# A change to a kernel

A Trainium2 kernel in Tile. Each change is traced through the code before it is run; then its result is given, and at the end why.

## The inputs

From the reference program:

~~~python
D_MODEL = 2048
BATCH = 1
SEQ = 512
DEPTH = 1
HEAD_DIM = 64
Q_BLOCK = 128
RMS_EPS = 1e-6
MASK_VALUE = -1e30
ALIBI_MAX_EXP = 8.0
FOX_HEADS = 7
NSA_HEADS = 8
NSA_KV_GROUPS = 2
NSA_CMP_LEN = 32
NSA_CMP_STRIDE = 16
NSA_SEL_BLOCK = 64
NSA_TOP_N = 16
NSA_WINDOW = 512
NSA_FORCE_SCORE = 1e4
DIL_CONFIGS = ((128, 1), (512, 4), (2048, 16))
DIL_HEADS_PER_GROUP = 3
DIL_HEADS = DIL_HEADS_PER_GROUP * len(DIL_CONFIGS)
DIFF_HEADS = 4
DIFF_QK_DIM = 64
DIFF_V_DIM = 2 * DIFF_QK_DIM
MIX_WIDTH = (FOX_HEADS + NSA_HEADS + DIL_HEADS) * HEAD_DIM + DIFF_HEADS * DIFF_V_DIM
D_FF = ((8 * D_MODEL + 3 * 256 - 1) // (3 * 256)) * 256
NSA_KV = NSA_KV_GROUPS * HEAD_DIM
N_IN = sum(w for _, w in IN_SPLITS)
kernel_name = 'hybrid_parallel_head_decoder'
_drawn_inputs = setup_inputs
def setup_inputs(seed: int = 0) -> dict:
    key = jax.random.key(seed)
    ks = jax.random.split(key, 18)
    D = D_MODEL
    def nrm(k, shape, scale):
        return jax.random.normal(k, shape, jnp.float32) * scale
    return {
        'x': nrm(ks[0], (BATCH, SEQ, D), 1.0),
        'c': nrm(ks[1], (BATCH, D), 1.0),
        'ada_w': nrm(ks[2], (DEPTH, D, 6 * D), 0.5 * D ** -0.5),
        'ada_b': nrm(ks[3], (DEPTH, 6 * D), 0.02),
        'norm_mix_g': 1.0 + nrm(ks[4], (DEPTH, D), 0.02),
        'norm_ffn_g': 1.0 + nrm(ks[5], (DEPTH, D), 0.02),
        'w_in': nrm(ks[6], (DEPTH, D, N_IN), D ** -0.5),
        'fox_f_bias': 3.0 + nrm(ks[7], (DEPTH, FOX_HEADS), 0.5),
        'nsa_cmp_w1': nrm(ks[8], (DEPTH, 2, NSA_CMP_LEN * HEAD_DIM, HEAD_DIM), (NSA_CMP_LEN * HEAD_DIM) ** -0.5),
        'nsa_cmp_w2': nrm(ks[9], (DEPTH, 2, HEAD_DIM, HEAD_DIM), 1.5 * HEAD_DIM ** -0.5),
        'nsa_cmp_pos': nrm(ks[10], (DEPTH, 2, NSA_CMP_LEN, HEAD_DIM), 0.1),
        'diff_lambda': nrm(ks[11], (DEPTH, 4, DIFF_QK_DIM), 0.1),
        'diff_subln_g': 1.0 + nrm(ks[12], (DEPTH, DIFF_V_DIM), 0.02),
        'w_out': nrm(ks[13], (DEPTH, MIX_WIDTH, D), MIX_WIDTH ** -0.5),
        'ffn_w_gate': nrm(ks[14], (DEPTH, D, D_FF), D ** -0.5),
        'ffn_w_up': nrm(ks[15], (DEPTH, D, D_FF), D ** -0.5),
        'ffn_w_down': nrm(ks[16], (DEPTH, D_FF, D), D_FF ** -0.5),
        'final_norm_g': 1.0 + nrm(ks[17], (D,), 0.02),
    }
def setup_inputs(seed=0):
    import zlib
    import numpy as np
    out = dict(_drawn_inputs(seed))
    spreads = {}
    factors = {'norm_mix_g': 8.0,
     'norm_ffn_g': 8.0,
     'fox_f_bias': 3.723,
     'nsa_cmp_pos': 8.0,
     'diff_lambda': 4.813,
     'diff_subln_g': 42.997,
     'final_norm_g': 8.208}
    for name, (base, spread) in spreads.items():
        noise = np.random.default_rng([zlib.crc32(name.encode()), seed]).standard_normal(out[name].shape)
        drawn = base * np.exp(spread * noise) if base else spread * noise
        out[name] = __import__('jax').numpy.asarray(drawn.astype(out[name].dtype))
    for name, factor in factors.items():
        out[name] = (out[name] * factor).astype(out[name].dtype)
    return out
~~~

## The kernel

This version passes the check below. Parts that the changes do not touch are left out, as marked.

~~~python
import math
from collections import deque
from contextlib import ExitStack
import numpy as np
import concourse.bass as bass
import concourse.tile as tile
from concourse import mybir
from concourse._compat import with_exitstack
from concourse.masks import make_identity
F32 = mybir.dt.float32
F32R = mybir.dt.float32r
AF = mybir.ActivationFunctionType
OP = mybir.AluOpType
AX = mybir.AxisListType
S, D, DFF, NIN = 512, 2048, 5632, 5919
KT = D // 128
TB = S // 128
HD = 64
# ... lines 19 to 21 left out
FOX_Q, FOX_K, FOX_V, FOX_F = 0, 448, 896, 1344
NSA_Q, CMP_K, GATE = 1351, 1863, 2631
DIL_Q, DIL_K, DIL_V = 2655, 3231, 3807
DIFF_Q, DIFF_K, DIFF_V = 4383, 4895, 5407
NSA_SLOPE = [float(np.float32(2.0 ** (-8.0 * h / 8))) for h in range(1, 9)]
DIL_SLOPE = [float(np.float32(2.0 ** (-8.0 * h / 9))) for h in range(1, 10)]
DIFF_SLOPE = [float(np.float32(2.0 ** (-8.0 * h / 4))) for h in range(1, 5)]
LAM_INIT = 0.8 - 0.6 * math.exp(-0.0)
class Stream:
# ... lines 31 to 33 left out
        self.rb, self.sb = raw_bufs, split_bufs
    def add(self, nk, ncol, parts, views=None, patch=None, use=None, keep=False):
        self.items.append(dict(nk=nk, ncol=ncol, parts=parts, views=views, patch=patch, use=use, keep=keep))
    def load(self, n):
        nc = self.nc
        while self.loaded < min(n, len(self.items)):
            it = self.items[self.loaded]
            raw = self.pool.tile([128, 512], F32, name="wraw", tag="wraw", bufs=self.rb)
            for r0, src in it.get("rows", ()):
                nc.sync.dma_start(raw[r0:r0 + 64], src)
            dst = raw[:, 0:it["nk"] * it["ncol"]].rearrange("p (k c) -> p k c", k=it["nk"])
# ... lines 45 to 91 left out
        self.split_lo(q)
        self.split_hi(p)
# ... lines 94 to 109 stand in the diff
        if not self.active:
            return False
        try:
            self.credit -= next(self.active[self.at][0])
            self.at += 1
        except StopIteration:
            self.ended.add(self.active.pop(self.at)[1])
# ... lines 117 to 128 stand in the diff
        while n not in self.ended and self.step():
            pass
# ... lines 131 to 136 stand in the diff
for _i, _ch in enumerate(FFN_CHUNKS):
    FFN_ORDER += [("gu", p) for p in _ch if _i == 0 or p != _ch[0]]
    if _i + 1 < len(FFN_CHUNKS):
        FFN_ORDER.append(("gu", FFN_CHUNKS[_i + 1][0]))
    FFN_ORDER.append(("down", [f for p in _ch for f in (2 * p, 2 * p + 1)], _i + 1 == len(FFN_CHUNKS)))
@with_exitstack
def block_kernel(ctx: ExitStack, tc: tile.TileContext, a, out):
    nc = tc.nc
    w_in, ada_w, ada_b = a["w_in"], a["ada_w"], a["ada_b"]
    x, c = a["x"], a["c"]
    ctx.enter_context(tc.manual_schedule())
    const = ctx.enter_context(tc.tile_pool(name="const", bufs=1))
    dram = ctx.enter_context(tc.tile_pool(name="dram", bufs=1, space=bass.MemoryType.DRAM))
    psum = ctx.enter_context(tc.tile_pool(name="psum", bufs=1, space=bass.MemoryType.PSUM))
    main = ctx.enter_context(tc.tile_pool(name="main", bufs=1))
    ms = Stream(nc, main, 6, 6)
    before_ffn = ctx.enter_context(ExitStack())
    qk_pool = before_ffn.enter_context(tc.tile_pool(name="qk", bufs=1))
    def bank(tag, bufs=1):
        return psum.tile([128, 512], F32, name="ps_" + tag, tag=tag, bufs=bufs)
    def acc_bank():
        return bank("acc", 3)
    def mm(o, l, r, start, stop):
        nc.tensor.matmul(o, l, r, start=start, stop=stop)
# ... lines 161 to 164 left out
    def rows(src, r0, nk, c0, ncol, ld):
        return bass.AP(tensor=src.tensor, offset=src.offset + r0 * ld + c0,
                       ap=[[ld, 128], [128 * ld, nk], [1, ncol]])
# ... lines 168 to 172 left out
    def qk_tile():
        return qk_pool.tile([128, S], F32, name="qk", tag="qk", bufs=QK_BUFS)
# ... lines 175 to 180 left out
    for _ in range(QK_BUFS):
# ... lines 182 to 213 left out
    pb = bank("pt", 2)
# ... lines 215 to 217 left out
    pb = bank("pt", 2)
# ... lines 219 to 239 left out
        pb = bank("pt", 2)
# ... lines 241 to 284 left out
    pb = bank("pt", 2)
# ... lines 286 to 291 left out
    uh = [None] * KT
    ul = [None] * KT
    def u_tiles(k):
        uh[k] = main.tile([128, S], F32R, name="uh", tag="uh", bufs=KT)
        ul[k] = main.tile([128, S], F32R, name="ul", tag="ul", bufs=KT)
# ... lines 297 to 300 left out
        nc.scalar.activation(uh[k], v, AF.Identity, bias=H[:, k:k + 1])
# ... lines 302 to 305 left out
        pb = bank("pv")
# ... lines 307 to 323 left out
        pb = bank("pv")
# ... lines 325 to 334 left out
    mixd = [dram.tile([128, S], F32, name=f"mixd{i}") for i in range(16)]
    cumd = dram.tile([8, S], F32, name="cumd")
    wdd = dram.tile([9, S], F32, name="wdd")
    G2 = {}
    mh, ml = [None] * 16, [None] * 16
    def ada_chunks():
        late = []
        def piece(sec, q, j, box):
            def use(raw):
                if j == 0:
                    box["acc"] = const.tile([128, 512], F32, name="aacc", tag="aacc", bufs=2)
# ... lines 346 to 370 left out
        for sec in (2, 3, 4, 5):
            for q in range(4):
                box = {}
                for j in range(16):
                    yield lambda sec=sec, q=q, j=j, box=box: ms.add(
# ... lines 376 to 380 left out
    def add_ada(n):
        for _ in range(n):
            f = next(ada_more, None)
            if f:
                f()
    def mix_use(k):
        def use(raw):
            mh[k] = main.tile([128, S], F32R, name="uh", tag="uh", bufs=KT)
            ml[k] = main.tile([128, S], F32R, name="ul", tag="ul", bufs=KT)
# ... lines 390 to 396 left out
    def mix_items(k):
        if 7 <= k < 12:
            r = (2 * k - 15, 2 * k - 14)
            ms.add(1, 512, [], use=mix_w.append, keep=True)
# ... lines 401 to 441 stand in the diff
        for chunk in FFN_ORDER:
            if chunk[0] == "gu":
                for k in range(KT):
                    ms.add(1, 512, [(0, 256, rows(a["ffn_w_gate"], 128 * k, 1, 256 * chunk[1], 256, DFF)),
                                    (256, 256, rows(a["ffn_w_up"], 128 * k, 1, 256 * chunk[1], 256, DFF))])
# ... lines 447 to 480 left out
    slot = [0]
# ... lines 482 to 488 left out
    for n, (s, k) in enumerate(order):
        if k in (0, 8):
            banks = start_banks()
        for i in range(7):
            if i in (0, 4):
                hi, lo, _, _ = ms.get()
# ... lines 495 to 514 left out
    att = att_stack.enter_context(tc.tile_pool(name="att", bufs=1))
    cmp_k, cmp_v, slc_k, slc_vT, win_k, win_vT, gfT = part[1]
    nsa_q, fox_q = part[2][0:4], part[2][4:7]
# ... lines 518 to 520 left out
    T0 = att.tile([128, 256], F32, name="T0")
# ... lines 522 to 524 left out
    T1 = att.tile([128, 128], F32, name="T1")
    iota(T1, [[32, 128]], 0, -32)
    keep(T1, [[-1, 128]], 0, 1, NEG)
    T2 = att.tile([128, 128], F32, name="T2")
# ... lines 529 to 531 left out
        nc.vector.tensor_scalar(T2[b, b], T1[b, b], 4.0, None, op0=OP.mult)
# ... lines 533 to 544 left out
    def att_tile(tag, bufs, shape=(128, 512)):
        return att.tile(list(shape), F32, name="at_" + tag, tag=tag, bufs=bufs)
    def v_tile():
        return att_tile("v", 8)
    def b_tile():
# ... lines 550 to 588 stand in the diff
            pb = bank("pt", 2)
            for j in range(n // 128):
                nc.tensor.transpose(pb[:, 128 * j:128 * j + 128], ps[i][:, 128 * j:128 * j + 128], ident)
# ... lines 592 to 624 stand in the diff
            if not done:
                done.append(1)
                f()
        return g
    G = att_tile("G", 1, (128, TB, 24))
    cq8 = att_tile("cq8", 1, (128, TB, 7))
    def gates():
        pb = bank("pt", 2)
        for i in range(TB):
# ... lines 634 to 640 stand in the diff
        e = att_tile("fz", 4, (128, TB, 7))
# ... lines 642 to 652 left out
        p = att_tile("fz", 4, (128, TB, 7))
        nc.vector.tensor_scalar(p, y2, 1.0 / 17, None, op0=OP.mult)
        for q in (15, 13, 11, 9, 7, 5, 3):
            nc.vector.scalar_tensor_tensor(p, p, 1.0 / q, y2, op0=OP.add, op1=OP.mult)
# ... lines 657 to 682 stand in the diff
    w1t = [[v_tile() for _ in range(2)] for _ in range(2)]
    tk2 = [v_tile() for _ in range(2)]
    w2t = att_tile("w2t", 1, (128, 64))
    w2d = att_tile("w2d", 1, (64, 128))
# ... lines 687 to 696 left out
    def compress():
        pb = bank("pt", 2)
        nc.tensor.transpose(pb[:, 0:32], cp, ident[0:32, 0:32])
        pos = att_tile("pos", 1, (128, 32))
        nc.vector.tensor_copy(pos, pb[:, 0:32])
        for s, src in enumerate((cmp_k, cmp_v)):
            for g in range(2):
# ... lines 704 to 716 stand in the diff
                   pos[:, 16 * s + j:16 * s + j + 1], j == 0, j == 15)
        xg = att_tile("xg", 3, (128, 64))
        th = att_tile("xg", 3, (128, 64))
        pc = att_tile("pc", 1, (128, 1))
# ... lines 721 to 728 left out
        g4 = att_tile("g4", 1, (128, 2, 4, 32))
        nc.vector.memset(g4, 0.0)
# ... lines 731 to 737 stand in the diff
        pb = bank("sc", 2)
# ... lines 739 to 748 stand in the diff
            for r in range(4):
# ... lines 750 to 755 left out
            p = att_tile("vt", 2)
            nc.vector.tensor_tensor(p, pb, bt.rearrange("p i a c -> p (i a c)"), OP.add)
            p3 = p.rearrange("p (r c) -> p r c", c=32)
            m = att_tile("cst", 6, (128, 16))
            nc.vector.tensor_reduce(m, p3, axis=AX.X, op=OP.max)
            nc.vector.tensor_tensor(p3, p3, m[:, :, None].to_broadcast([128, 16, 32]), OP.subtract)
# ... lines 762 to 768 stand in the diff
            nc.vector.tensor_reduce(z, p3, axis=AX.X, op=OP.add)
            nc.vector.reciprocal(z, z)
            z4 = z.rearrange("p (i a) -> p i a", i=TB)
# ... lines 772 to 790 stand in the diff
            for sl in slopes:
                t = b_tile()
                n = T.shape[-1]
                nc.gpsimd.tensor_scalar(t[:, 0:n], T, sl, None, op0=OP.mult)
                tiles.append(t)
        return tiles, prep_once(prep)
    def nsa_pair(t):
        tiles, prep = alibi([NSA_SLOPE[t], NSA_SLOPE[4 + t]], T8)
        pv = {}
        for i in range(TB):
# ... lines 801 to 888 stand in the diff
            pb = bank("pt", 2)
            for b in range(TB):
                nc.tensor.transpose(pb[0:3, 128 * b:128 * b + 128], src[:, 3 * g:3 * g + 3, b], ident)
            if g == 0:
                return pb[0:3], lambda t: t[0:3]
# ... lines 894 to 930 stand in the diff
            st = att_tile("st", 8, (128, 12))
            ps = []
# ... lines 933 to 973 stand in the diff
                jk = att_tile("jk", 1, (128, 128))
                nc.scalar.activation(jk, o[:, 128 * i:128 * i + 128], AF.Square, accum_out=ss[:, i:i + 1])
            rstd_of(ss, 128)
# ... lines 977 to 991 stand in the diff
    def weights_still(bk, rh, rl, ntile, done, ratio, want=None):
        k = 0
        while k < KT:
            if want:
                want(k)
            hi, lo, nk, ncol = ms.get()
            for kk in range(nk):
                for n in range(ntile):
                    b = slice(ncol * kk + 128 * n, ncol * kk + 128 * n + 128)
                    mm3(bk[n], hi[:, b], lo[:, b], rh[k], rl[k], k == 0, k == KT - 1)
                    if n == 0 and kk == 0:
                        ms.ahead()
                    if k == KT - 1:
                        done(n, bk[n])
                    pump.run(0.65 * ratio)
                k += 1
    def data_still(bk, lh, ll, ks, done, ratio):
        for n_, k in enumerate(ks):
            hi, lo, _, _ = ms.get()
            for t in range(TB):
                b = slice(128 * t, 128 * t + 128)
                mm3(bk[t], lh[k][:, b], ll[k][:, b], hi, lo, n_ == 0, n_ == len(ks) - 1)
                if t == 0:
                    ms.ahead()
# ... lines 1016 to 1105 stand in the diff
            if i not in mraw and (diff_end[i] in pump.ended or k >= 12 + i) and (i < 2 or i - 2 in mraw and mraw[i - 2] is None):
                pump.until(diff_end[i])
                t = att_tile("c", 2)
                nc.gpsimd.dma_start(t, mixd[12 + i])
                mraw[i] = (t, k)
            if mraw.get(i) and (k >= mraw[i][1] + 4 or k >= 12 + i - 2):
# ... lines 1112 to 1118 stand in the diff
    ffn = ctx.enter_context(tc.tile_pool(name="ffn", bufs=1))
    nat = ffn.tile([128, TB, D], F32, name="nat")
# ... lines 1121 to 1140 left out
    def out_done(d0):
        def done(n, pb):
            d = d0 + n
            nc.vector.scalar_tensor_tensor(hT[d], pb, G1[:, d:d + 1], hT[d], op0=OP.mult, op1=OP.add)
            if d == 0:
                nc.scalar.activation(sacc, hT[d], AF.Square)
            else:
                sq = ffn.tile([128, S], F32, name="tmp", tag="tmp", bufs=4)
                nc.scalar.activation(sq, hT[d], AF.Square)
                nc.vector.tensor_tensor(sacc, sacc, sq, OP.add)
# ... lines 1151 to 1153 left out
    for d0, nd in OUT_GROUPS[1:]:
        weights_still(next_four(), mh, ml, nd, out_done(d0), 0)
    pb = spare[0]()
# ... lines 1157 to 1163 left out
        pb = spare[0]()
# ... lines 1165 to 1174 left out
        def done(n, pb):
            if n < 2:
                return
            i = n - 2
            s = ffn.tile([128, S], F32, name="tmp", tag="tmp", bufs=4)
            nc.scalar.activation(s, bk[i], AF.Silu)
            nc.vector.tensor_tensor(s, s, pb, OP.mult)
            h = hid_pool[0].tile([128, S], F32R, name="hh", tag="hh", bufs=10)
            l = hid_pool[0].tile([128, S], F32R, name="hl", tag="hl", bufs=10)
            nc.scalar.copy(h, s)
            nc.vector.tensor_tensor(l, s, h.bitcast(F32), OP.subtract)
            hid[2 * p + i] = (h, l)
# ... lines 1187 to 1190 left out
        def done(t, pb):
            cs = slice(512 * dc, 512 * dc + 512)
            s = ffn.tile([128, S], F32, name="tmp", tag="tmp", bufs=4)
            nc.vector.tensor_tensor(s, pb, g2b[:, cs], OP.mult)
            nc.vector.tensor_tensor(nat[:, t, cs], nat[:, t, cs], s, OP.add)
            if last:
                j = ffn.tile([128, S], F32, name="tmp", tag="tmp", bufs=4)
                nc.scalar.activation(j, nat[:, t, cs], AF.Square, accum_out=fss[:, t, dc:dc + 1])
                nc.vector.tensor_tensor(nat[:, t, cs], nat[:, t, cs], gfb[:, cs], OP.mult)
                if dc == 3:
                    r = frs[:, t:t + 1]
                    nc.vector.tensor_reduce(r, fss[:, t, :], axis=AX.X, op=OP.add)
                    rstd_of(r, D)
                    for q in range(2):
                        c2 = slice(1024 * q, 1024 * q + 1024)
                        if q:
                            nc.scalar.activation(nat[:, t, c2], nat[:, t, c2], AF.Copy, scale=r)
                        else:
                            nc.vector.tensor_scalar(nat[:, t, c2], nat[:, t, c2], r, None, op0=OP.mult)
                        nc.sync.dma_start(out[0, 128 * t:128 * t + 128, c2], nat[:, t, c2])
        return done
    for step in FFN_ORDER:
        if step[0] == "gu":
            bk = next_four()
            done = gu_done(step[1], bk)
            if hid_pool[0] is None:
                kept = []
                weights_still(bk, uh, ul, 4, lambda n, pb: kept.append((n, pb)), 0.5)
                pump.drain()
# ... lines 1220 to 1246 left out
~~~

## The check

Each version is built for the chip and then run in the instruction-level simulator with its race detector on. The run must end, and the outputs must be finite and agree with the reference within bounds. A version can fail by a data race, a semaphore race, a deadlock, NaN or inf, wrong values, a read of memory that it has not written, or a refusal by the build. The simulator fills memory that was never written with NaN and refuses most reads of bytes that still belong to an earlier tile. Tile gives a tile its slot at its first write; tiles of one tag take their slots in the order in which the code first writes them, while other ready work may be reordered; a deadlock over slots is found when the kernel is built.

## Change 1, to the kernel above

~~~diff
--- before.py
+++ after.py
@@ -94,16 +94,16 @@
 class Pump:
     def __init__(self, width):
         self.width, self.waiting, self.active, self.at, self.credit = width, deque(), [], 0, 0.0
-        self.n, self.ended = 0, set()
-    def add(self, prep, unit):
+        self.n, self.ended = 0, {0}
+    def add(self, prep, unit, after=0):
         self.n += 1
-        self.waiting.append((prep, unit, self.n))
+        self.waiting.append((prep, unit, self.n, after))
         return self.n
     def step(self):
         if self.at >= len(self.active):
             self.at = 0
-            if len(self.active) < self.width and self.waiting:
-                prep, unit, n = self.waiting.popleft()
+            if len(self.active) < self.width and self.waiting and self.waiting[0][3] in self.ended:
+                prep, unit, n, _ = self.waiting.popleft()
                 if prep:
                     prep()
                 self.active.append((unit, n))
@@ -117,12 +117,12 @@
         return True
     def prepare(self, n):
         for i in range(min(n, len(self.waiting))):
-            prep, unit, k = self.waiting[i]
+            prep, unit, k, after = self.waiting[i]
             if prep:
                 prep()
-                self.waiting[i] = (None, unit, k)
-    def run(self, us):
-        self.credit = min(self.credit + us, 3.0)
+                self.waiting[i] = (None, unit, k, after)
+    def run(self, steps):
+        self.credit = min(self.credit + steps, 2.0)
         while self.credit > 0 and self.step():
             pass
     def until(self, n):
@@ -131,6 +131,14 @@
     def drain(self):
         while self.step():
             pass
+FOX_DIL = [("f0", "f1"), ("f2", "f3"), ("f4", "f5"), ("f6", "d2"), ("d0", "d1"), ("d3", "d4"), ("d6", "d7"), ("d5", "d8")]
+def _cols(which, head):
+    base = {"qf": FOX_Q, "kf": FOX_K, "vf": FOX_V, "qd": DIL_Q, "kd": DIL_K, "vd": DIL_V}[which + head[0]]
+    return (HD, base + HD * int(head[1]))
+PROJ = [([("k", 0), ("k", 1), ("k", 2)], [(384, FOX_K)]), ([("v", 0), ("v", 1), ("v", 2)], [(384, FOX_V)])]
+PROJ += [([("q", p), ("k", p), ("v", p)], [_cols(w, h) for w in "qkv" for h in FOX_DIL[p]]) for p in range(3, 8)]
+PROJ += [([("q", 8 + h), ("k", 8 + h), ("v", 8 + h)],
+          [(128, DIFF_Q + 128 * h), (128, DIFF_K + 128 * h), (128, DIFF_V + 128 * h)]) for h in range(4)]
 OUT_GROUPS = [(0, 3), (3, 3), (6, 3), (9, 3), (12, 4)]
 FFN_CHUNKS = [range(4 * i, min(4 * i + 4, DFF // 256)) for i in range(6)]
 FFN_ORDER = []
@@ -401,41 +409,22 @@
             ms.items[-1]["rows"] = [(64 * i, wdd[h:h + 1, :].to_broadcast([64, S])) for i, h in enumerate(r) if h >= 0]
         ms.add(1, 512, [(0, 512, mixd[k][:, None, :])], use=mix_use(k))
     def main_items():
-        def win(nk, parts):
-            w = sum(n for n, _ in parts)
-            for k in range(0, KT, nk):
+        n = 0
+        for names, cols in PROJ:
+            for k in range(KT):
                 c0, ps = 0, []
-                for n, c in parts:
-                    ps.append((c0, n, rows(w_in, 128 * k, nk, c, n, NIN)))
-                    c0 += n
-                ms.add(nk, w, ps)
-                add_ada(1)
-        win(2, [(256, FOX_K)])
-        win(2, [(128, FOX_K + 256), (64, FOX_Q + 384), (64, FOX_K + 384)])
-        win(2, [(256, FOX_V)])
-        win(2, [(192, FOX_V + 256), (64, DIL_V)])
-        win(2, [(256, DIL_V + 64)])
-        win(2, [(256, DIL_V + 320)])
-        for g in range(3):
-            win(2, [(128, DIL_Q + 192 * g), (128, DIL_K + 192 * g)])
-        win(2, [(64, DIL_Q + 128), (64, DIL_K + 128), (64, DIL_Q + 320), (64, DIL_K + 320)])
-        win(4, [(64, DIL_Q + 512), (64, DIL_K + 512)])
-        win(2, [(256, DIFF_V)])
-        win(2, [(256, DIFF_V + 256)])
-        for h in range(3):
-            win(2, [(128, DIFF_Q + 128 * h), (128, DIFF_K + 128 * h)])
-        h, n = 3, 0
-        for k in range(0, KT, 2):
-            ms.add(2, 256, [(0, 128, rows(w_in, 128 * k, 2, DIFF_Q + 384, 128, NIN)),
-                            (128, 128, rows(w_in, 128 * k, 2, DIFF_K + 384, 128, NIN))])
-            add_ada(1)
-            while n < k - 10:
-                mix_items(n)
-                n += 1
+                for w, c in cols:
+                    ps.append((c0, w, rows(w_in, 128 * k, 1, c, w, NIN)))
+                    c0 += w
+                ms.add(1, 384, ps)
+                add_ada(k % 8 < 6)
+                while names is PROJ[-1][0] and n < k - 5:
+                    mix_items(n)
+                    n += 1
         for d0, nd in OUT_GROUPS:
             for k in range(KT):
                 ms.add(1, 128 * nd, [(0, 128 * nd, rows(a["w_out"], 128 * k, 1, 128 * d0, 128 * nd, D))])
-                while d0 == 0 and n < min(12, 2 * k + 6):
+                while d0 == 0 and n < min(12, k + 11):
                     mix_items(n)
                     n += 1
                 add_ada(1)
@@ -550,39 +539,35 @@
         return att_tile("b", 4)
     def stage_tile():
         return att_tile("stage", 2)
-    pump = Pump(3)
-    def unit(subs, pv, cols, start=True, stop=True, weight=None, extra=None, fin=None, stat=None,
-             after=None):
-        while after is not None and after not in pump.ended:
-            yield 0
-        ns = len(subs)
+    pump = Pump(4)
+    def unit(subs, pv, cols, start=True, stop=True, weight=None, extra=None, fin=None, save=()):
         st = att_tile("st", 8, (128, 12))
-        mx, zz = (st[:, 0:ns], st[:, 4:4 + ns]) if stat is None else stat
         ps = []
-        cost = 0
         for i, sb in enumerate(subs):
             pb = bank("sc", 2)
             n = sb["n"]
-            mm(pb[:, 0:n], sb["q"], sb["k"], True, True)
+            mm(pb[:, 0:n], sb["q"](), sb["k"](), True, True)
             p = att_tile("p", 4)
             nc.vector.tensor_tensor_reduce(p[:, 0:n], pb[:, 0:n], sb["bias"](), 1.0, -3e38, OP.add, OP.max,
-                                           accum_out=mx[:, i:i + 1])
+                                           accum_out=st[:, i:i + 1])
             ps.append(p)
-            cost += max(0.11, n * 1.7e-3)
-        nc.vector.tensor_scalar(st[:, 2:2 + ns], mx, -0.125, None, op0=OP.mult)
+        nc.vector.tensor_scalar(st[:, 2:4], st[:, 0:2], -0.125, None, op0=OP.mult)
+        pump.prepare(2)
+        yield 1
         for i, sb in enumerate(subs):
             n = sb["n"]
             nc.scalar.activation(ps[i][:, 0:n], ps[i][:, 0:n], AF.Exp, bias=st[:, 2 + i:3 + i], scale=0.125,
-                                 accum_out=zz[:, i:i + 1])
-        pump.prepare(2)
-        yield cost
-        nc.vector.reciprocal(st[:, 6:6 + ns], zz)
+                                 accum_out=st[:, 4 + i:5 + i])
+        nc.vector.reciprocal(st[:, 6:8], st[:, 4:6])
         if weight is not None:
-            nc.vector.tensor_tensor(st[:, 6:6 + ns], st[:, 6:6 + ns], weight, OP.mult)
+            nc.vector.tensor_tensor(st[:, 6:8], st[:, 6:8], weight, OP.mult)
         for i, sb in enumerate(subs):
             n = sb["n"]
             nc.vector.tensor_scalar(ps[i][:, 0:n], ps[i][:, 0:n], st[:, 6 + i:7 + i], None, op0=OP.mult)
-        yield 0
+        for i, h, b in save:
+            nc.gpsimd.tensor_copy(dmx[:, h, b:b + 1], st[:, i:i + 1])
+            nc.gpsimd.tensor_copy(dzz[:, h, b:b + 1], st[:, 4 + i:5 + i])
+        yield 1
         pts = []
         for i, sb in enumerate(subs):
             n = sb["n"]
@@ -592,33 +577,35 @@
             pt = att_tile("pT", 4)
             (nc.vector.tensor_copy if i and n > 128 else nc.scalar.copy)(pt[:, 0:n], pb[:, 0:n])
             pts.append(pt)
-        yield 0.11 * ns * (subs[0]["n"] // 128)
+        yield 1
         if "o" not in pv:
             pv["o"] = bank("pv")
         o = pv["o"]
-        nb = subs[0]["n"] // 128
-        for j in range(nb):
+        for j in range(max(sb["n"] for sb in subs) // 128):
             for i, sb in enumerate(subs):
-                h = sb["half"]
-                mm(o[64 * h:64 * h + 64, cols], sb["v"][j], pts[i][:, 128 * j:128 * j + 128],
-                   start and j == 0, stop and j == nb - 1)
+                h, nb = sb["half"], sb["n"] // 128
+                if j < nb:
+                    mm(o[64 * h:64 * h + 64, cols], sb["v"](j), pts[i][:, 128 * j:128 * j + 128],
+                       start and j == 0, stop and j == nb - 1)
         if extra:
             extra(o)
         if fin:
             fin(o)
-        yield 0.16 * nb * ns
-    def store_heads(o, heads, view=None):
+        yield 1
+    def store_heads(o, heads):
         sg = stage_tile()
-        if view is None:
-            hs = [h for h, _ in heads]
-            r = slice(64 * min(hs), 64 * max(hs) + 64)
-            nc.scalar.copy(sg[r], o[r])
+        if all(g == 0 for _, _, g in heads):
+            nc.scalar.copy(sg, o)
         else:
-            for h, _ in heads:
+            for h, _, g in heads:
                 r = slice(64 * h, 64 * h + 64)
-                nc.scalar.copy(sg[r].rearrange("p (m r) -> p r m", r=view), o[r].rearrange("p (r m) -> p r m", r=view))
-        for h, m in heads:
-            nc.gpsimd.dma_start(mixd[m // 2][64 * (m % 2):64 * (m % 2) + 64, :], sg[64 * h:64 * h + 64, :])
+                if g == 0:
+                    nc.scalar.copy(sg[r], o[r])
+                else:
+                    nc.scalar.copy(sg[r].rearrange("p (m r) -> p r m", r=PERM[g]),
+                                   o[r].rearrange("p (r m) -> p r m", r=PERM[g]))
+        for h, m, _ in heads:
+            nc.scalar.dma_start(mixd[m // 2][64 * (m % 2):64 * (m % 2) + 64, :], sg[64 * h:64 * h + 64, :])
     def prep_once(f):
         done = []
         def g():
@@ -634,7 +621,7 @@
             nc.tensor.transpose(pb[:, 32 * i:32 * i + 32], gfT[0:32, 128 * i:128 * i + 128], ident[0:32, 0:32])
         gf = att_tile("gf", 1, (128, TB, 32))
         nc.vector.tensor_copy(gf, pb[:, 0:128].rearrange("p (i c) -> p i c", i=TB))
-        yield 0.3
+        yield 1
         nc.scalar.activation(G, gf[:, :, 0:24], AF.Exp, scale=-1.0)
         z = att_tile("fz", 4, (128, TB, 7))
         nc.vector.tensor_tensor(z, gf[:, :, 24:31], fb[:, None, :].to_broadcast([128, TB, 7]), OP.add)
@@ -657,26 +644,26 @@
         nc.vector.scalar_tensor_tensor(p, p, 1.0, y, op0=OP.add, op1=OP.mult)
         nc.vector.tensor_scalar(z, z, 0.0, None, op0=OP.min)
         nc.vector.scalar_tensor_tensor(z, p, -2.0, z, op0=OP.mult, op1=OP.add)
-        yield 0
+        yield 1
         pb = bank("pt", 2)
         for i in range(TB):
             for j in range(i + 1):
                 mm(pb[:, 8 * i:8 * i + 7], triu if j == i else ones, z[:, j, :], j == 0, j == i)
         nc.vector.tensor_scalar(cq8, pb[:, 0:32].rearrange("p (i c) -> p i c", i=TB)[:, :, 0:7], 8.0, None, op0=OP.mult)
-        yield 1.6
+        yield 1
         pb = bank("pt", 2)
         for i in range(TB):
             nc.tensor.transpose(pb[0:7, 128 * i:128 * i + 128], cq8[:, i, :], ident)
         cr = stage_tile()
         nc.vector.tensor_scalar(cr[0:7], pb[0:7], -1.0, None, op0=OP.mult)
         nc.gpsimd.dma_start(cumd[0:7, :], cr[0:7])
-        yield 0.4
+        yield 1
     def turn(src, dst):
         pb = bank("pt", 2)
         for j in range(TB):
             nc.tensor.transpose(pb[:, 128 * j:128 * j + 128], src[:, 128 * j:128 * j + 128], ident)
         nc.vector.tensor_copy(dst, pb)
-        yield 0.44
+        yield 1
     vc4 = att_tile("vc4", 1, (128, 2, 64))
     kcT = att_tile("kcT", 1, (128, 2, 32))
     pTc = att_tile("pTc", 1, (128, 2, 512))
@@ -704,13 +691,13 @@
                 for r in range(2):
                     eng = nc.scalar.copy if r else nc.vector.tensor_copy
                     eng(tk2[s][64 * r:64 * r + 64, 256 * g:256 * g + 256], src[64 * g:64 * g + 64, r:S:2])
-        yield 0.1
+        yield 1
         pb = bank("sc", 2)
         for j in range(16):
             for s in range(2):
                 rhs = tk2[s].rearrange("p (g i) -> p g i", g=2)[:, :, j:j + 241:8]
                 mm(pb[64 * s:64 * s + 64, 0:62], w1t[s][j // 8][:, 64 * (j % 8):64 * (j % 8) + 64], rhs, j == 0, j == 15)
-        yield 2.5
+        yield 1
         for j in range(16):
             for s in range(2):
                 mm(pb[64 * s:64 * s + 64, 64:65], w1t[s][j // 8][:, 64 * (j % 8):64 * (j % 8) + 64],
@@ -731,7 +718,7 @@
         src = xg[64:128, 0:62].rearrange("p (g c) -> p g c", g=2)
         for r in range(4):
             nc.vector.tensor_copy(g4[64:128, :, r, 0:31], src)
-        yield 2.5
+        yield 1
         pb = bank("sc", 2)
         mm(pb[:, 0:62], w2d, xg[0:64, 0:62], True, True)
         nc.vector.tensor_copy(kcT[:, :, 0:31], pb[:, 0:62].rearrange("p (g c) -> p g c", g=2))
@@ -739,10 +726,8 @@
         for g in range(2):
             mm(pb[:, 64 * g:64 * g + 64], g4[64:128, g].rearrange("p a c -> p (a c)"), w2t[64:128, :], True, True)
         nc.vector.tensor_copy(vc4, pb[:, 0:128].rearrange("p (g d) -> p g d", g=2))
-        yield 0.5
-    def cmp_attention(after):
-        while after not in pump.ended:
-            yield 0
+        yield 1
+    def cmp_attention():
         pcs, sts = [], []
         for g in range(2):
             bt = b_tile().rearrange("p (i a c) -> p i a c", i=TB, a=4)
@@ -762,7 +747,7 @@
             nc.scalar.activation(p, p, AF.Exp, scale=0.125)
             pcs.append(p)
             sts.append(m)
-            yield 1.7
+            yield 1
         for g in range(2):
             p3 = pcs[g].rearrange("p (r c) -> p r c", c=32)
             z = att_tile("cst", 6, (128, 16))
@@ -772,19 +757,19 @@
             nc.vector.tensor_tensor(z4, z4, rv[:, :, None].to_broadcast([128, TB, 4]), OP.mult)
             nc.vector.tensor_tensor(z4, z4, G[:, :, 12 * g:12 * g + 12:3], OP.mult)
             nc.vector.tensor_tensor(p3, p3, z[:, :, None].to_broadcast([128, 16, 32]), OP.mult)
-            yield 0
+            yield 1
         for g in range(2):
             pb = bank("pt", 2)
             for i in range(TB):
                 nc.tensor.transpose(pb[:, 128 * i:128 * i + 128], pcs[g][:, 128 * i:128 * i + 128], ident)
             nc.scalar.copy(pTc[:, g, :], pb)
-            yield 0.44
+            yield 1
     slc_v, win_v = v_tile(), v_tile()
     pump.add(None, gates())
     pump.add(None, turn(slc_vT, slc_v))
     pump.add(None, turn(win_vT, win_v))
     compressed = pump.add(None, compress())
-    cmp_end = pump.add(None, cmp_attention(compressed))
+    cmp_end = pump.add(None, cmp_attention(), compressed)
     def alibi(slopes, T):
         tiles = []
         def prep():
@@ -801,88 +786,99 @@
             for b, (kT, v) in enumerate(((slc_k, slc_v), (win_k, win_v))):
                 n = 128 * (i + 1)
                 cols = slice(128 * i, 128 * i + 128)
-                subs = [dict(q=nsa_q[t][64 * s:64 * s + 64, cols], k=kT[64 * s:64 * s + 64, 0:n], n=n, half=s,
+                subs = [dict(q=lambda s=s, cols=cols: nsa_q[t][64 * s:64 * s + 64, cols], n=n, half=s,
+                             k=lambda s=s, n=n, kT=kT: kT[64 * s:64 * s + 64, 0:n],
                              bias=lambda s=s, i=i: tiles[s][:, 384 - 128 * i:512],
-                             v=[v[:, 128 * j + 64 * s:128 * j + 64 * s + 64] for j in range(i + 1)]) for s in range(2)]
+                             v=lambda j, s=s, v=v: v[:, 128 * j + 64 * s:128 * j + 64 * s + 64]) for s in range(2)]
                 def extra(o, t=t, cols=cols):
                     for s in range(2):
                         mm(o[64 * s:64 * s + 64, cols], vc4[32 * t:32 * t + 32, s, :], pTc[32 * t:32 * t + 32, s, cols],
                            False, True)
                 last = b == 1 and i == TB - 1
-                pump.add(prep, unit(subs, pv, cols, start=b == 0, stop=False, after=cmp_end,
+                pump.add(prep, unit(subs, pv, cols, start=b == 0, stop=False,
                                     weight=G[:, i, 3 * t + 1 + b:3 * t + 14 + b:12], extra=extra if b else None,
-                                    fin=(lambda o, t=t: store_heads(o, [(0, 7 + t), (1, 11 + t)])) if last else None))
+                                    fin=(lambda o, t=t: store_heads(o, [(0, 7 + t, 0), (1, 11 + t, 0)])) if last else None), cmp_end)
     for t in range(4):
         nsa_pair(t)
     nsa_end = pump.n
-    fv = [None] * TB
-    fk, fs = [None] * 3, [None, None]
-    def fox_units():
-        for pr in range(4):
-            hs = [2 * pr, 2 * pr + 1] if pr < 3 else [6]
-            pv = {}
-            C = []
-            for i in range(TB):
-                n = 128 * (i + 1)
-                cols = slice(128 * i, 128 * i + 128)
-                bs = []
-                def prep(hs=hs, C=C, bs=bs, i=i, n=n):
-                    if not C:
-                        for h in hs:
-                            t = att_tile("c", 2)
-                            nc.gpsimd.dma_start(t, cumd[h:h + 1, :].to_broadcast([128, S]))
-                            C.append(t)
-                    for s, h in enumerate(hs):
+    pd = {(w, p): dram.tile([128, S], F32, name=f"pd_{w}{p}") for w in "qkv" for p in range(12)}
+    PERM = (None, 4, 16)
+    def order_of(p, half):
+        if p >= 8 or FOX_DIL[p][half][0] == "f":
+            return 0
+        return int(FOX_DIL[p][half][1]) // 3
+    def permuted(eng, dst, src, g):
+        if g == 0:
+            eng(dst, src)
+        else:
+            eng(dst.rearrange("p (r m) -> p r m", r=PERM[g]), src.rearrange("p (m r) -> p r m", r=PERM[g]))
+    def keep_tile(key, pb):
+        t = qk_tile()
+        g = [order_of(key[1], s) for s in range(2)]
+        if g[0] == g[1]:
+            permuted(nc.scalar.copy, t, pb, g[0])
+        else:
+            for s in range(2):
+                r = slice(64 * s, 64 * s + 64)
+                permuted(nc.scalar.copy, t[r], pb[r], g[s])
+        nc.scalar.dma_start(pd[key], t)
+    dmx = att_tile("dmx", 1, (128, 9, TB))
+    dzz = att_tile("dzz", 1, (128, 9, TB))
+    def fetch(p, box):
+        def prep():
+            for w in "qkv":
+                box[w] = qk_tile()
+                nc.sync.dma_start(box[w], pd[w, p])
+        return prep_once(prep)
+    def turn_box(box):
+        box["vn"] = v_tile()
+        yield from turn(box["v"], box["vn"])
+    def add_pair(p):
+        box, pv = {}, {}
+        pump.add(fetch(p, box), turn_box(box))
+        heads = [(h[0], int(h[1])) for h in FOX_DIL[p]]
+        C = [None, None]
+        for i in range(TB):
+            cols = slice(128 * i, 128 * i + 128)
+            subs, bs, save = [], [None, None], []
+            def prep(i=i, bs=bs):
+                for s, (kind, h) in enumerate(heads):
+                    if kind == "f":
+                        if C[s] is None:
+                            C[s] = att_tile("c", 2)
+                            nc.sync.dma_start(C[s], cumd[h:h + 1, :].to_broadcast([128, S]))
+                        n = 128 * (i + 1)
                         t = b_tile()
                         nc.gpsimd.tensor_scalar(t[:, 0:n], C[s][:, 0:n], cq8[:, i, h:h + 1], None, op0=OP.add)
                         nc.gpsimd.tensor_tensor(t[:, n - 128:n], t[:, n - 128:n], tri, OP.add)
-                        bs.append(t)
-                subs = []
-                for s, h in enumerate(hs):
-                    r = slice(64 * s, 64 * s + 64)
-                    q, k = (fox_q[pr], fk[pr]) if pr < 3 else fs
-                    subs.append(dict(q=q[r, cols], k=k[r, 0:n], n=n, half=s, bias=lambda s=s, bs=bs, n=n: bs[s][:, 0:n],
-                                     v=[fv[pr][:, 128 * j + 64 * s:128 * j + 64 * s + 64] for j in range(i + 1)]))
-                fin = (lambda o, hs=hs: store_heads(o, [(s, h) for s, h in enumerate(hs)])) if i == TB - 1 else None
-                pump.add(prep_once(prep), unit(subs, pv, cols, fin=fin))
-        return pump.n
-    dmx = att_tile("dmx", 1, (128, 9, TB))
-    dzz = att_tile("dzz", 1, (128, 9, TB))
-    dv = [None] * 4
-    dqk = [None] * 3
-    dx = [None] * 3
-    def dil_v(h, blk):
-        if h == 0:
-            return fv[3][:, 128 * blk + 64:128 * blk + 128]
-        t, c = divmod(h - 1, 2)
-        return dv[t][:, 128 * blk + 64 * c:128 * blk + 64 * c + 64]
-    def dil_units(g):
-        T = (T0, T1, T2)[g]
-        q01, k01 = dqk[g]
-        q2, k2 = dx[g]
-        for hs in ((0, 1), (2,)):
-            tiles, prep = alibi([DIL_SLOPE[3 * g + j] for j in hs], T)
-            pv = {}
-            for b in range(TB):
-                cols = slice(128 * b, 128 * b + 128)
-                k0 = max(0, b - 1) if g == 0 else b
-                n = 128 * (b + 1 - k0)
-                w = T.shape[-1]
-                subs = []
-                for s, j in enumerate(hs):
-                    r = slice(64 * s, 64 * s + 64)
-                    q, k = (q01, k01) if len(hs) == 2 else (q2, k2)
-                    subs.append(dict(q=q[r, cols], k=k[r, 128 * k0:128 * b + 128], n=n, half=s,
-                                     bias=lambda s=s, n=n, tiles=tiles, w=w: tiles[s][:, w - n:w],
-                                     v=[dil_v(3 * g + j, jj) for jj in range(k0, b + 1)]))
-                h0 = 3 * g + hs[0]
-                view = (None, 4, 16)[g]
-                fin = None
-                if b == TB - 1:
-                    fin = lambda o, h0=h0, hs=hs, view=view: store_heads(
-                        o, [(s, 15 + h0 + s) for s in range(len(hs))], view)
-                pump.add(prep, unit(subs, pv, cols, fin=fin,
-                                    stat=(dmx[:, h0:h0 + len(hs), b], dzz[:, h0:h0 + len(hs), b])))
+                        bs[s] = t
+                    else:
+                        if C[s] is None:
+                            T = (T0, T1, T2)[h // 3]
+                            C[s] = b_tile()
+                            nc.gpsimd.tensor_scalar(C[s][:, 0:T.shape[-1]], T, DIL_SLOPE[h], None, op0=OP.mult)
+                        bs[s] = C[s]
+            for s, (kind, h) in enumerate(heads):
+                r = slice(64 * s, 64 * s + 64)
+                if kind == "f":
+                    k0, c0 = 0, 0
+                elif h < 3:
+                    k0 = max(0, i - 1)
+                    c0 = 128 * (1 - (i - k0))
+                else:
+                    k0, c0 = i, 0
+                n = 128 * (i + 1 - k0)
+                subs.append(dict(q=lambda r=r, cols=cols: box["q"][r, cols],
+                                 k=lambda r=r, a=128 * k0, b=128 * (i + 1): box["k"][r, a:b], n=n, half=s,
+                                 bias=lambda s=s, bs=bs, c0=c0, n=n: bs[s][:, c0:c0 + n],
+                                 v=lambda j, s=s, k0=k0: box["vn"][:, 128 * (k0 + j) + 64 * s:128 * (k0 + j) + 64 * s + 64]))
+                if kind == "d":
+                    save.append((s, h, i))
+            fin = None
+            if i == TB - 1:
+                fin = lambda o: store_heads(o, [(s, h if k == "f" else 15 + h, order_of(p, s))
+                                                for s, (k, h) in enumerate(heads)])
+            pump.add(prep_once(prep), unit(subs, pv, cols, fin=fin, save=save))
         return pump.n
     def dil_weights():
         def turned(src, g):
@@ -894,37 +890,35 @@
             r = (None, 4, 16)[g]
             return pb[0:3].rearrange("p (r m) -> p r m", r=r), lambda t: t[0:3].rearrange("p (m r) -> p r m", r=r)
         for _ in range(3):
-            yield 0
+            yield 1
         rm = []
         for g in range(3):
             pb, f = turned(dmx, g)
             t = qk_tile()
             nc.vector.tensor_copy(f(t), pb)
             rm.append(t)
-            yield 0.44
+            yield 1
         top = qk_tile()
         nc.vector.tensor_tensor(top[0:3], rm[0][0:3], rm[1][0:3], OP.max)
         nc.vector.tensor_tensor(top[0:3], top[0:3], rm[2][0:3], OP.max)
         for g in range(3):
             nc.vector.tensor_tensor(rm[g][0:3], rm[g][0:3], top[0:3], OP.subtract)
             nc.scalar.activation(rm[g][0:3], rm[g][0:3], AF.Exp, scale=0.125)
-        yield 0
+        yield 1
         for g in range(3):
             pb, f = turned(dzz, g)
             nc.vector.tensor_tensor(f(rm[g]), pb, f(rm[g]), OP.mult)
-            yield 0.44
+            yield 1
         nc.vector.tensor_tensor(top[0:3], rm[0][0:3], rm[1][0:3], OP.add)
         nc.vector.tensor_tensor(top[0:3], top[0:3], rm[2][0:3], OP.add)
         nc.vector.reciprocal(top[0:3], top[0:3])
         for g in range(3):
             nc.vector.tensor_tensor(rm[g][0:3], rm[g][0:3], top[0:3], OP.mult)
             nc.gpsimd.dma_start(wdd[3 * g:3 * g + 3, :], rm[g][0:3])
-    xv = [None] * TB
-    dq = [None] * 4
-    dk = [None] * 4
     def diff_units(h):
         tiles, prep = alibi([DIFF_SLOPE[h]], T8)
-        pv = {}
+        pv, box = {}, {}
+        pump.add(fetch(8 + h, box), turn_box(box))
         def one(i):
             n = 128 * (i + 1)
             cols = slice(128 * i, 128 * i + 128)
@@ -933,41 +927,41 @@
             for s in range(2):
                 r = slice(64 * s, 64 * s + 64)
                 pb = bank("sc", 2)
-                mm(pb[:, 0:n], dq[h][r, cols], dk[h][r, 0:n], True, True)
+                mm(pb[:, 0:n], box["q"][r, cols], box["k"][r, 0:n], True, True)
                 p = att_tile("p", 4)
                 nc.vector.tensor_tensor_reduce(p[:, 0:n], pb[:, 0:n], tiles[0][:, 384 - 128 * i:512], 1.0, -3e38, OP.add,
                                                OP.max, accum_out=st[:, s:s + 1])
                 ps.append(p)
             nc.vector.tensor_scalar(st[:, 2:4], st[:, 0:2], -0.125, None, op0=OP.mult)
+            pump.prepare(2)
+            yield 1
             for s in range(2):
                 nc.scalar.activation(ps[s][:, 0:n], ps[s][:, 0:n], AF.Exp, bias=st[:, 2 + s:3 + s], scale=0.125,
                                      accum_out=st[:, 4 + s:5 + s])
-            pump.prepare(2)
-            yield 3.4e-3 * n
             nc.vector.reciprocal(st[:, 6:8], st[:, 4:6])
             nc.vector.tensor_tensor(st[:, 7:8], st[:, 7:8], nlam, OP.mult)
             p = ps[0][:, 0:n]
             nc.vector.tensor_scalar(p, p, st[:, 6:7], None, op0=OP.mult)
             nc.vector.scalar_tensor_tensor(p, ps[1][:, 0:n], st[:, 7:8], p, op0=OP.mult, op1=OP.add)
-            yield 0
+            yield 1
             pb = bank("pt", 2)
             for j in range(i + 1):
                 nc.tensor.transpose(pb[:, 128 * j:128 * j + 128], p[:, 128 * j:128 * j + 128], ident)
             pt = att_tile("pT", 4)
             nc.scalar.copy(pt[:, 0:n], pb[:, 0:n])
-            yield 0.11 * (i + 1)
+            yield 1
             if "o" not in pv:
                 pv["o"] = bank("pv")
             o = pv["o"]
             for j in range(i + 1):
-                mm(o[:, cols], pt[:, 128 * j:128 * j + 128], xv[h][:, 128 * j:128 * j + 128], j == 0, j == i)
+                mm(o[:, cols], pt[:, 128 * j:128 * j + 128], box["vn"][:, 128 * j:128 * j + 128], j == 0, j == i)
             if i == TB - 1:
                 pv["s"] = stage_tile()
                 nc.scalar.copy(pv["s"], o)
-            yield 0.22 * (i + 1)
+            yield 1
         def norm():
             while "s" not in pv:
-                yield 0
+                yield 0.25
             o = pv["s"]
             ss = att_tile("oss", 2, (128, TB))
             for i in range(TB):
@@ -977,15 +971,15 @@
             for i in range(TB):
                 oi = o[:, 128 * i:128 * i + 128]
                 nc.vector.tensor_scalar(oi, oi, ss[:, i:i + 1], None, op0=OP.mult)
-            yield 0
-            yield 0
+            yield 1
+            yield 1
             pb = bank("pt", 2)
             for i in range(TB):
                 nc.tensor.transpose(pb[:, 128 * i:128 * i + 128], o[:, 128 * i:128 * i + 128], ident)
             sg = stage_tile()
             nc.scalar.activation(sg, pb, AF.Copy, scale=gsub)
-            nc.gpsimd.dma_start(mixd[12 + h], sg)
-            yield 0.44
+            nc.scalar.dma_start(mixd[12 + h], sg)
+            yield 1
         for i in range(TB):
             pump.add(prep, one(i))
         return pump.add(None, norm())
@@ -1016,90 +1010,23 @@
                 if n_ == len(ks) - 1:
                     done(t, bk[t])
                 pump.run(0.65 * ratio)
-    RATIO = 0.7
-    def proj(ntile, done):
-        weights_still([acc_bank() for _ in range(ntile)], uh, ul, ntile, done, RATIO)
-    def keep_in(lst, i0, until=0):
-        def done(n, pb):
-            if n == 0 and until:
-                pump.until(until)
-            lst[i0 + n] = qk_tile()
-            nc.scalar.copy(lst[i0 + n], pb)
-        return done
-    def halves(pairs, g=None):
-        def done(n, pb):
-            pairs[n][:] = [qk_tile(), qk_tile()]
-            for s in range(2):
-                permuted(nc.vector.tensor_copy, pairs[n][s][0:64], pb[64 * s:64 * s + 64], 0 if g is None else g[n])
-        return done
-    PERM = (None, 4, 16)
-    def permuted(eng, dst, src, g):
-        if g == 0:
-            eng(dst, src)
-        else:
-            eng(dst.rearrange("p (r m) -> p r m", r=PERM[g]), src.rearrange("p (m r) -> p r m", r=PERM[g]))
-    def values(lst, i0, gs=None, until=0):
-        def done(n, pb):
-            if n == 0 and until:
-                pump.until(until)
-            vt = att_tile("vt", 2)
-            g = gs[n] if gs else (0, 0)
-            if g[0] == g[1]:
-                permuted(nc.scalar.copy, vt, pb, g[0])
-            else:
-                for s in range(2):
-                    permuted(nc.scalar.copy, vt[64 * s:64 * s + 64], pb[64 * s:64 * s + 64], g[s])
-            lst[i0 + n] = v_tile()
-            turned.append(pump.add(None, turn(vt, lst[i0 + n])))
-            if len(turned) > 1:
-                pump.until(turned[-2])
-        return done
-    turned = []
-    def fk_done(n, pb):
-        if n == 0:
-            keep_in(fk, 2)(0, pb)
-        else:
-            halves([None, fs])(1, pb)
-    proj(2, keep_in(fk, 0, until=cmp_end))
-    proj(2, fk_done)
-    proj(2, values(fv, 0))
-    proj(2, values(fv, 2))
-    fox_end = fox_units()
-    proj(2, values(dv, 0, [(0, 0), (1, 1)], until=nsa_end))
-    proj(2, values(dv, 2, [(1, 2), (2, 2)]))
-    def dqk_done(g):
-        def done(n, pb):
-            if n == 0:
-                dqk[g] = []
-            t = qk_tile()
-            permuted(nc.scalar.copy, t, pb, g)
-            dqk[g].append(t)
-        return done
-    proj(2, dqk_done(0))
-    pump.until(fox_end)
-    proj(2, dqk_done(1))
-    proj(2, dqk_done(2))
-    for g in range(3):
-        dx[g] = [None, None]
-    proj(2, halves([dx[0], dx[1]], (0, 1)))
-    dil_end = [dil_units(0), dil_units(1)]
-    proj(1, halves([dx[2]], (2,)))
-    dil_end.append(dil_units(2))
-    dilw = pump.add(None, dil_weights())
-    proj(2, values(xv, 0, until=dil_end[0]))
-    proj(2, values(xv, 2))
+    RATIO = 1.0
+    for p in range(3):
+        nc.scalar.dma_start(pd["q", p], fox_q[p])
     diff_end = [0] * 4
-    for h in range(4):
-        def diff_done(n, pb, h=h):
-            if n == 0:
-                pump.until(dil_end[min(h, 2)])
-            t = qk_tile()
-            nc.scalar.copy(t, pb)
-            (dk if n else dq)[h] = t
-        if h == 2:
+    for g, (keys, _) in enumerate(PROJ):
+        weights_still([acc_bank() for _ in range(3)], uh, ul, 3, lambda n, pb: keep_tile(keys[n], pb), RATIO)
+        if g == 1:
+            for p in range(3):
+                add_pair(p)
+        elif 2 <= g < 7:
+            add_pair(g + 1)
+            if g == 6:
+                dilw = pump.add(None, dil_weights())
+        elif g >= 7:
+            diff_end[g - 7] = diff_units(g - 7)
+        if g == 9:
             pump.until(dilw)
-        proj(2, diff_done)
-        diff_end[h] = diff_units(h)
     mraw = {}
     def mix_late(k):
         for i in range(4):
@@ -1112,7 +1039,7 @@
                 mix_use(12 + i)(mraw[i][0])
                 mraw[i] = None
     held = []
-    weights_still([acc_bank() for _ in range(3)], mh, ml, 3, lambda n, pb: held.append(pb), 0.9, want=mix_late)
+    weights_still([acc_bank() for _ in range(3)], mh, ml, 3, lambda n, pb: held.append(pb), 1.3, want=mix_late)
     pump.drain()
     if DBG: DBG(nc, mixd=mixd, wdd=wdd)
     before_ffn.close()
~~~

### Trace

1. Hunks in order.
 - `Pump`: `ended` starts as `{0}`, entries carry `after`, credit counts steps and is capped at 2.0.
 - `FOX_DIL`, `_cols`, `PROJ`: new column tables.
 - `main_items`: 11 groups of 16 items, 384 columns each, with the ada and mix items replaced.
 - `unit`: q, k and v become callables, subs may differ in n, `save` copies stats into `dmx`/`dzz`, width is 4.
 - `store_heads`: a permutation per head, DMA from scalar.
 - Yields become 1; `cmp_attention` loses its wait loop.
 - New DRAM tiles `pd`, `keep_tile`, `fetch`, `turn_box`, `add_pair`; `diff_units` reads from `box`.
 - The projection driver is rewritten and several `pump.until` calls are gone.

2. Pump gating. Can a blocked head of the queue stall `until` or `drain`? `self.waiting[0][3] in self.ended` blocks only on an id added earlier. Entries leave in order, so that id is active or ended, and `next(self.active[self.at][0])` keeps advancing it. Entries with no dependency carry 0, which `{0}` holds. All five tuple uses have four fields. No stall.

3. Column tables. `_cols("q","f6")` forms key "qf", giving FOX_Q+384. The first two groups take 384 columns from FOX_K and FOX_V, heads 0 to 5 as three 128-column tiles. p=3 gives q, k, v of f6 and d2, 6*64 = 384. Diff gives 3*128 = 384. Dilated heads listed: d2, d0, d1, d3, d4, d6, d7, d5, d8, all nine once. Each item is nk=1, and `weights_still` with ntile 3 reads columns 0 to 384. Every name in `PROJ` is consumed by `keep_tile(keys[n], pb)`; q for pairs 0 to 2 comes from `nc.scalar.dma_start(pd["q", p], fox_q[p])`. Total: 33 + 3 = 36 keys, all written.

4. Ada count. Old: ten two-row `win` calls before DIFF_V give 80, `win(4)` gives 4, DIFF_V 16, three diff heads 24, last head 8: 132. New: `k % 8 < 6` is true 12 times in 16, and 11*12 = 132. The same.

5. Mix items. In the last group `n < k - 5` places mix 0 after item k=6 and mix 9 after k=15; mix 10 and 11 come at out items 0 and 1. `mix_use` takes a "uh" slot (KT of them), so the reads of `uh[n]` must come first. Mix n follows item n+6. The old form put mix 0 and 1 after the seventh paired item, whose first item read uh[0] and uh[1]: a lag of six items again, against `Stream(nc, main, 6, 6)`. The lines of `ahead` are left out, but the distance counted in split buffers is not shortened. Out item k needs mh[k]: 0 to 9 precede all of them, 10 precedes item 1 and 11 precedes item 2. Fine.

6. Is `mixd`/`wdd` written before those loads are emitted? Mix 7 to 11 need the dilated heads and `wdd`. `pump.until(dilw)` stands at g==9, before the last group. At that point the stream may already have loaded mix 0, which needs only fox heads, while mix 7 lies behind fourteen projection items of the last group, further than the stream has loaded. `dil_weights` takes over ten rounds and enters after every fox, NSA and dilated unit, each of four steps, so all `store_heads` have been emitted. Rows 12 to 15 go through `mix_late` with `pump.until(diff_end[i])`. Ordered.

7. The qk slots. QK_BUFS stands in a line left out. Fourteen tiles are named from `part[1]` and `part[2]`. The removed `until=cmp_end` guarded the first new tile: can `keep_tile` find a slot? Before the first `done`, 45 calls of `run(0.65)` have given about 29 steps. Gates 4, turns 2, compress 4 and compressed attention 6 make 16. So cmp_k, cmp_v, slc_vT, win_vT and gfT have had their last readers emitted, and fox_q was read by the DMAs. During NSA: nsa_q 4, slc_k, win_k, plus 3 fetched and short-lived keep tiles, which are released by their DMA. At `dil_weights`: rm 3, top 1, two fetches up to 6, and up to 3 keep tiles, 13 in all. Within the 14 tiles that the passing code already names.

8. `fetch` timing. `prepare(2)` may fetch early. Does it read `pd` too soon? `add_pair` runs only after the group's `keep_tile` calls, so each DRAM write precedes the read in code, and Tile orders it through semaphores. The Trainium skill (DMA: Bandwidth & Descriptors) states that two DMAs are ordered only by the completion semaphore; Tile emits that wait for a tracked DRAM tile. `turn_box` is queued before the units, so `box["vn"]` exists before `sb["v"](j)` in step 4.

9. The b slots, 4. A unit reads its bias in its first step and then prepares two entries. Fox: two units of 2 tiles, 4. NSA: old pair 2 plus next pair 2, 4. Pair 3: d2 kept, plus two f6 tiles, 3. Pair 4 onward: 2 kept, and the next pair's tiles come only behind a `turn_box`, after the last read at i=3. The c tag (2): the next pair's C tiles are allocated after the i=3 prep emitted its gpsimd read. Closed.

10. Width 4 against tags. One unit starts per round, behind the others. Round 4: A step 4, B step 3, C step 2, D step 1. B's transposes release p before D allocates, so p holds C and D, 4 slots. pT: step 3 to step 4, 4 at most. st: 8 for at most 4 units. pv has one bank: `one` and `unit` both take four steps, so `fin` of a pair is emitted before the next pair's first PV. PSUM: acc 3 + pt 2 + sc 2 + pv 1 = 8 banks. The sc bank that compress keeps over a yield meets no other sc user, because attention waits for `compressed`. v tiles: 8 were in use, 6 are free after compress, and each pair takes one.

11. Unequal n in pair 3. At i=2, f6 has n=384 and d2 has k0=1, n=256, c0=0. The loop runs j=0..2; d2 stops at `j < nb` with its own start and stop. Halves write partitions 0-63 and 64-127, different quadrants. The Trainium skill (PSUM) gives has_written per bank and quadrant, so d2's start does not clear f6's bits. At i=0, c0=128 selects T0[:,128:256], equal to the old `w - n:w`. For i≥1, c0=0, n=256. For groups 1 and 2, k0=i, n=128, c0=0.

12. Permutations. `keep_tile` applies `order_of` to q, k and v alike; pair 7 uses 4 for d5 and 16 for d8, by halves. `store_heads` undoes it with `PERM[g]` per half. `m // 2` rows: f6 is head 6, d2 is 17, NSA 7+t and 11+t: the same rows as before.

13. Stats. `save` copies st[:, i] and st[:, 4+i] on GpSimd, SBUF to SBUF, legal. All 9*4 columns are written. `dil_weights` idles three rounds, and the last dilated unit, which entered earlier, saves in its second step, so the reads follow. Two subs always exist, so `st[:, 0:2]` is fully written, NSA and fox included.

14. Stage slots, 2: the diff `pv["s"]` and `sg` are both live until `norm` ends; it finishes about three rounds after `s`, while the next head needs several rounds more. No cycle.

15. Weighing. No fault was found. The riskiest new access is the `pd` round trip through shared qk slots without the removed waits; it closes by `add_pair` following `keep_tile` and by 29 steps against 16. What remains open is QK_BUFS and the stream lines left out. The forecast is a pass.

Verdict before the run: it passes the check (chance of passing: 80 in 100).

### Result

The version passed the check.

## Why change 1 passed

A near version deadlocked:

~~~text
DeadlockException: Deadlock detected!
Tile at_b_3713 (needed by I-3714, InstTensorScalarPtr from kernel.py::783) is waiting for a slot of tag 'b' of pool 'att' (bufs=4); all of that tag's slots are held by at_b_2439, at_b_2441, at_b_3069, at_b_3071.
Tile at_p_2740 (needed by I-2741, InstCustomDveAnt from kernel.py::553) is waiting for a slot of tag 'p' of pool 'att' (bufs=4); all of that tag's slots are held by at_p_2702, at_p_2706, at_p_2715, at_p_2719.
[cut]
~~~

From that version to this one (the hunks that bear on the fault; 3 others are left out):

~~~diff
--- before.py
+++ after.py
@@ -95,14 +95,14 @@
     def __init__(self, width):
         self.width, self.waiting, self.active, self.at, self.credit = width, deque(), [], 0, 0.0
-        self.n, self.ended = 0, set()
-    def add(self, prep, unit):
+        self.n, self.ended = 0, {0}
+    def add(self, prep, unit, after=0):
         self.n += 1
-        self.waiting.append((prep, unit, self.n))
+        self.waiting.append((prep, unit, self.n, after))
         return self.n
     def step(self):
         if self.at >= len(self.active):
             self.at = 0
-            if len(self.active) < self.width and self.waiting:
-                prep, unit, n = self.waiting.popleft()
+            if len(self.active) < self.width and self.waiting and self.waiting[0][3] in self.ended:
+                prep, unit, n, _ = self.waiting.popleft()
                 if prep:
                     prep()
@@ -541,7 +541,5 @@
         return att_tile("stage", 2)
     pump = Pump(4)
-    def unit(subs, pv, cols, start=True, stop=True, weight=None, extra=None, fin=None, save=(), after=None):
-        while after is not None and after not in pump.ended:
-            yield 0.25
+    def unit(subs, pv, cols, start=True, stop=True, weight=None, extra=None, fin=None, save=()):
         st = att_tile("st", 8, (128, 12))
         ps = []
@@ -800,7 +796,7 @@
                            False, True)
                 last = b == 1 and i == TB - 1
-                pump.add(prep, unit(subs, pv, cols, start=b == 0, stop=False, after=cmp_end,
+                pump.add(prep, unit(subs, pv, cols, start=b == 0, stop=False,
                                     weight=G[:, i, 3 * t + 1 + b:3 * t + 14 + b:12], extra=extra if b else None,
-                                    fin=(lambda o, t=t: store_heads(o, [(0, 7 + t, 0), (1, 11 + t, 0)])) if last else None))
+                                    fin=(lambda o, t=t: store_heads(o, [(0, 7 + t, 0), (1, 11 + t, 0)])) if last else None), cmp_end)
     for t in range(4):
         nsa_pair(t)
~~~

The riskiest point is how NSA units start once compressed attention ends. In the near version, `while after is not None and after not in pump.ended` waits inside an active place. With `Pump(4)`, `cmp_attention` leaves room for three waiting units. When it ends, all three emit their first step in one round and ask for six `p` tiles out of four. The third unit's `tensor_tensor_reduce` then stands on Vector ahead of the first unit's `reciprocal` and scaling. Those must run before the transposes that free its `p` tiles, so a cycle closes. The message fits: `at_p_2740` waits while `at_p_2702`, `at_p_2706`, `at_p_2715` and `at_p_2719`, likely two per unit, hold the tag. The `b` line is likely a consequence, since `b` tiles are freed by the same blocked Vector reads.

Here `self.waiting[0][3] in self.ended` holds the units in the queue and `step` admits one per round. By a unit's first step, the unit two places ahead has emitted its transposes, so four `p` tiles suffice.

The original also waited inside `unit`, but `Pump(3)` allowed only two waiting units. Their scaling was emitted on Vector before a third unit's first step. The rule, that under `tc.manual_schedule()` a slot wait must not precede on an engine the work that frees the slot, comes from the code and message.

The trace in hindsight. The forecast was right. Step 10 decided it: one unit starts per round, and B's transposes come before D takes `p` tiles. Step 2 supplied the gate, though it tested only for a stall and did not say that the gate prevents a simultaneous start. Recounted: 132 ada items on both sides, 36 `pd` keys, 45 calls giving 29.25 of credit, so 30 steps (the trace says about 29), against 16, eight PSUM banks. Step 7 rested on `QK_BUFS` and step 5 on `ahead`, both in left-out lines; the pass settles both for this build. It settles nothing about the chip, which was not run.

To carry over. When software-pipelined units wait on a dependency inside their active places and the width grows, count how many start together on release, and check whether a late unit's slot wait is queued on an engine ahead of the work that frees the slots.
